# A change to a kernel

A Trainium2 kernel in raw Bass. Each change is traced through the code before it is run; then its result is given, and at the end why.

## The inputs

From the reference program:

~~~python
D_MODEL = 1024
BATCH = 1
SEQ = 512
DEPTH = 1
HEAD_DIM = 64
N_HEADS = D_MODEL // HEAD_DIM
N_HEADS_A = N_HEADS // 2
N_HEADS_B = N_HEADS - N_HEADS_A
DILATED_CONFIGS = ((128, 1), (512, 4), (2048, 16))
BLOCK = 128
KV_RANK = D_MODEL // 8
IDX_HEADS = 8
IDX_DIM = 64
IDX_SCALE = (IDX_HEADS * IDX_DIM) ** -0.5
TOPK_MAX = 256
D_FF = -(-8 * D_MODEL // (3 * 256)) * 256
EPS = 1e-6
SPLITS = (N_HEADS_A * HEAD_DIM, N_HEADS_A * HEAD_DIM, N_HEADS_A * HEAD_DIM,
          N_HEADS_B * HEAD_DIM, KV_RANK,
          IDX_HEADS * IDX_DIM, IDX_DIM, IDX_HEADS)
D_IN = sum(SPLITS)
D_MIX = 2 * D_MODEL
D_CONV = D_MIX // 2
D_LRU = D_MIX - D_CONV
CONV_GROUPS = 8
LRU_HEADS = 8
LRU_HEAD_DIM = D_LRU // LRU_HEADS
CONV_KERNEL = 31
SHORT_CONV = 4
LRU_C = 8.0
D_IN_2 = 3 * D_CONV + 2 * D_LRU
_drawn_inputs = setup_inputs
def setup_inputs(seed=0):
    out = dict(first_inputs(seed))
    for name, value in second_inputs(seed + 1).items():
        if name != "x":
            out[name + "_2"] = value
    return out
def setup_inputs(seed=0):
    import zlib
    import numpy as np
    out = dict(_drawn_inputs(seed))
    spreads = {}
    factors = {'b_ada': 3.321,
     'g_attn': 3.475,
     'kv_norm_g': 8.0,
     'g_ffn': 8.0,
     'dw_b_2': 6.475,
     'cln_g_2': 3.789,
     'cln_b_2': 8.0,
     'pw2_b_2': 7.011,
     'br_2': 46.048,
     'bi_2': 8.0}
    for name, (base, spread) in spreads.items():
        noise = np.random.default_rng([zlib.crc32(name.encode()), seed]).standard_normal(out[name].shape)
        drawn = base * np.exp(spread * noise) if base else spread * noise
        out[name] = __import__('jax').numpy.asarray(drawn.astype(out[name].dtype))
    for name, factor in factors.items():
        out[name] = (out[name] * factor).astype(out[name].dtype)
    return out
~~~

## The kernel

This version passes the check below. Parts that the changes do not touch are left out, as marked.

~~~python
from contextlib import ExitStack
import concourse.bass as bass
from concourse import mybir
F32 = mybir.dt.float32
F32R = mybir.dt.float32r
ALU = mybir.AluOpType
ACT = mybir.ActivationFunctionType
P = 128
T = 512
TT = T // P
D = 1024
KD = D // P
# ... lines 13 to 19 left out
NCOL = 256
CONV = 31
SHORT = 4
PADV, PADL = CONV - 1, SHORT - 1
# ... lines 24 to 26 left out
N_IN = len(W_IN_COLS)
C_OUT = N_IN
# ... lines 29 to 39 left out
ADA_PAIRS = ((0, 4), (1, 5), (2, 6), (3, 7))
# ... lines 41 to 85 left out
VECS = [("b_ada", 48), ("mod_b_2", 24), ("g_attn", 8), ("g_ffn", 8), ("g_final", 8), ("norm_g_2", 8),
        ("final_g_2", 8), ("cln_g_2", 8), ("cln_b_2", 8), ("pw2_b_2", 8), ("sc_b_2", 8), ("dw_b_2", 8),
        ("br_2", 8), ("bi_2", 8), ("lam_2", 8), ("sc_w_2", 32), ("pad", 48), ("dw_w_2", 248)]
VROW = {}
_at = 0
# ... lines 91 to 97 stand in the diff
        offset = [nc.sbuf_base + (-nc.sbuf_base) % 64]
        def fixed(name, shape, dt=F32, at=None):
            n = 4
            for s in shape[1:]:
                n *= s
            if at is None:
                at = offset[0]
                offset[0] += (n + 63) // 64 * 64
                assert offset[0] <= nc.sbuf_usable_end, (name, offset[0])
            return nc.alloc_sbuf_tensor_at(name, shape, dt, offset=at), at
        def sem(name):
            return ctx.enter_context(nc.semaphore(name))
        xT, _ = fixed("xT", [P, KD, T])
        act_hi, at_hi = fixed("act_hi", [P, KD, T], F32R)
        act_lo, at_lo = fixed("act_lo", [P, KD, T], F32R)
        w_stage = [fixed(f"w_stage{b}", [P, KD, NCOL])[0] for b in range(2)]
        w_hi = [fixed(f"w_hi{b}", [P, KD, NCOL], F32R)[0] for b in range(2)]
        w_lo = [fixed(f"w_lo{b}", [P, KD, NCOL], F32R)[0] for b in range(2)]
        tmp = [fixed(f"tmp{b}", [P, T])[0] for b in range(4)]
        rstd, _ = fixed("rstd", [P, T])
        ident, _ = fixed("ident_sb", [P, P])
        ones, _ = fixed("ones", [P, P])
        vcol, _ = fixed("vcol", [P, 512])
# ... lines 121 to 124 left out
        eps, _ = fixed("eps", [P, 1])
# ... lines 126 to 128 left out
        cols, _ = fixed("norm_columns", [P, 8, TT], at=at_negmax)
# ... lines 130 to 132 left out
        nothing, _ = fixed("nothing", [P, 8], at=at_expinv)
# ... lines 134 to 146 left out
        x_nat, _ = fixed("x_nat", [P, TT, D], at=at_qa)
# ... lines 148 to 171 left out
        x_sq, _ = fixed("x_squared", [P, TT, D], at=at_lo)
        ada_row = [ada_acc[o % 2][:, o // 2 % 2, :] for o in range(4)]
        wiT, _ = fixed("wiT", [P, T], at=at_comb[0])
        vrow, _ = fixed("vrow", [P, 4, P], at=at_wuv)
# ... lines 176 to 197 left out
        psum = ctx.enter_context(nc.psum_tensor("bank", [P, 8, 512], F32))
        bank = [psum[:, b, :] for b in range(8)]
# ... lines 200 to 208 left out
        s_vec = sem("vector_rows_loaded")
        s_x = [sem(f"x_loaded{t}") for t in range(TT)]
        s_late = sem("head_weights_loaded")
        s_lruw = sem("lru_weights_loaded")
        s_stage = [sem(f"w_stage_loaded{b}") for b in range(2)]
        s_hi = sem("w_hi_ready")
        s_lo = sem("w_lo_ready")
        s_wused = sem("w_used")
# ... lines 217 to 228 left out
        s_cact = sem("c_act_ready")
        s_vt = sem("vectors_turned")
        s_vcol = sem("vcol_ready")
        s_xt = sem("x_turned")
# ... lines 233 to 238 stand in the diff
        s_gsqused = sem("gained_squares_added")
        s_col = sem("column_sums_ready")
        s_mq = sem("second_mean_square_ready")
        s_diag = sem("diagonal_ready")
        s_diag1 = sem("second_diagonal_ready")
        s_spread = sem("rstd_spread")
# ... lines 245 to 251 left out
        s_acc = sem("in_acc_ready")
# ... lines 253 to 320 left out
        s_yclo = sem("yc_lo_ready")
        s_lam = sem("lam_step")
        s_lama = sem("lam_act")
        s_ot = sem("out_turned")
# ... lines 325 to 344 stand in the diff
            return (tmp + [rstd])[b][:].rearrange("p (s c) -> p s c", s=2)
        def ada_wait(engine, c):
            engine.wait_ge(s_ada[ADA_BUF[c]], 16 * ada_use(c))
        def w_cols(w, k0, kn, c0):
            return w.rearrange("(k p) c -> p k c", p=P)[:, k0:k0 + kn, bass.ds(c0, NCOL)]
        @block.sync
        def _(sp):
            def w_dma(n, src, half=None):
                b = n % 2 if half is None else half[0]
                if half is None:
                    if n >= 2:
                        sp.wait_ge(s_lo, n - 1)
                else:
                    sp.wait_ge(s_lo, n - 1)
                kn, cn = src.shape[1], src.shape[2]
                sp.dma_start(w_stage[b][:, 0:kn, 0:cn], src).then_inc(s_stage[b], 16)
            def ada_dma(c):
# ... lines 362 to 367 left out
                elif ADA_BUF[c] == 3:
                    sp.wait_ge(s_xt, KD)
                w, j = (a["w_ada"], c) if c < ADA1 else (a["mod_w_2"], c - ADA1)
                src = w.rearrange("(p t) c -> p t c", t=KD)[:, :, j * NCOL:(j + 1) * NCOL]
                sp.dma_start(ada_stage[c][:], src).then_inc(s_ada[ADA_BUF[c]], 16)
            sp.dma_start(c_sb[:, 0, :], a["c"].rearrange("o (p t) -> (o p) t", t=KD)).then_inc(s_c, 16)
            sp.dma_start(c_sb[:, 1, :], a["c_2"].rearrange("o (p t) -> (o p) t", t=KD)).then_inc(s_c, 16)
            sp.dma_start(ident[:], a["ident"]).then_inc(s_ident, 16)
            for t in range(TT):
                sp.dma_start(x_nat[:, t, :], a["x"][t * P:(t + 1) * P, :]).then_inc(s_x[t], 16)
# ... lines 378 to 397 left out
            for n in range(N_IN - 4):
                if ADA_FIRST + 4 + n < ADA_ATT:
                    ada_dma(ADA_FIRST + 4 + n)
                if n == 3:
                    sp.wait_ge(s_vt, 1)
# ... lines 403 to 419 left out
            with sp.Fori(2, KF // 2 + 2) as j:
# ... lines 421 to 423 left out
                sp.dma_start(ada2_stage[:], a["mod_w_2"].rearrange("(p t) c -> p t c", t=KD)[
                    :, :, bass.ds(j * NCOL + (ADA_LOOP - ADA1 - 2) * NCOL, NCOL)]).then_inc(s_adaloop, 16)
            def late_dma(b):
                c = ADA_LATE[b]
                w, j = (a["w_ada"], c) if c < ADA1 else (a["mod_w_2"], c - ADA1)
                sp.dma_start(late_stage[b][:], w.rearrange("(p t) c -> p t c", t=KD)[:, :, j * NCOL:(j + 1) * NCOL]).then_inc(
                    s_late_ada[b], 16)
            for n in range(12):
# ... lines 432 to 436 left out
                if n == 1:
                    sp.wait_ge(s_wused, C_DOWN)
# ... lines 439 to 453 left out
            for s in range(2 * TT):
                half, t = divmod(s, TT)
                cols = slice(half * D // 2, (half + 1) * D // 2)
                sp.wait_ge(s_on, s + 1)
                sp.dma_start(out[t * P:(t + 1) * P, cols], o_nat[:, t, cols]).then_inc(s_out, 16)
            sp.wait_ge(s_out, 16 * 2 * TT)
        @block.gpsimd
        def _(pool):
            def lo(n, b):
                pool.wait_ge(s_hi, n + 1)
                nc.gpsimd.tensor_tensor(w_lo[b][:], w_stage[b][:], w_hi[b][:].bitcast(F32),
                                        ALU.subtract).then_inc(s_lo, 1)
            slopes = [2.0 ** (-8.0 * (g + 1.0) / 16) for g in range(16)]
            def make_table(g):
# ... lines 468 to 475 left out
                m = nc.gpsimd.tensor_scalar(table[g % 4][:], dist[:], float(slopes[2 * h + kind]), 0.0, ALU.mult, ALU.add)
                if kind == 0:
                    m.then_inc(s_tabm, 1)
# ... lines 479 to 485 stand in the diff
                    make_table(0)
                    make_table(1)
                if n == C_OUT - 1:
# ... lines 489 to 492 left out
            for h in range(NH):
                make_table(NH + h)
                pool.wait_ge(s_tab, NH + h + 1)
                for i in range(TT):
# ... lines 497 to 502 left out
                    if i == 0:
                        nc.gpsimd.tensor_tensor(comb[s % 2][:, 0:n], t, causal[:, 0, :], ALU.add).then_inc(s_comb, 1)
                    else:
                        nc.gpsimd.tensor_tensor(comb[s % 2][:, 0:n], t, work[i][:], ALU.add).then_inc(s_comb, 1)
# ... lines 507 to 516 left out
            for p in range(KD // 2):
# ... lines 518 to 523 left out
                for k in (2 * p, 2 * p + 1):
                    pool.wait_ge(s_lhi, k + 1)
                    nc.gpsimd.tensor_tensor(lru_lo[:, k, 0:T], hidden[k % 2][:], lru_hi[:, k, :].bitcast(F32),
                                            ALU.subtract).then_inc(s_llo, 1)
# ... lines 528 to 531 left out
        def _(pe):
            def chunk_ready(n):
                pe.wait_ge(s_lo, n + 1)
            def normed_parts(j, k):
                pe.wait_ge(s_alo, KD * j + k + 1)
            def tile(dst, b, cols, n_k, rhs_hi, rhs_lo, first=True, last=True, wait=None, halfway=None):
# ... lines 538 to 547 left out
            def abreast(tiles, j, ks=range(KD)):
                for k in ks:
                    normed_parts(j, k)
                    for dst, b, cols, ready in tiles:
                        wh, wl = w_hi[b][:, k, cols], w_lo[b][:, k, cols]
                        pe.matmul(dst, wh, act_hi[:, k, :], start=(k == 0), stop=False)
                        pe.matmul(dst, wh, act_lo[:, k, :], start=False, stop=False)
                        mm = pe.matmul(dst, wl, act_hi[:, k, :], start=False, stop=(k == KD - 1))
                        if k == KD - 1:
                            mm.then_inc(ready, 1)
            def tile_tokens(dst, b, cols, t, wait=None):
# ... lines 559 to 582 left out
            def spread(more=None):
                pe.wait_ge(s_diag, TT * (norms[0] + 1))
                mm = pe.matmul(bank[4][:], ones[:], rstd[:], start=True, stop=True).then_inc(s_spread, 1)
                if more is not None:
                    pe.wait_ge(s_diag1, TT)
                    pe.matmul(bank[5][:], ones[:], more[:], start=True, stop=True).then_inc(s_spread1, 1)
# ... lines 589 to 606 left out
            def ada_rows(o):
# ... lines 608 to 611 left out
                for t in range(KD):
                    r = 32 * (t % 4)
                    mm = pe.matmul(bank[5 + o % 2][r:r + 1, 0:NCOL], c_act[:, 0, t:t + 1], ada_stage[c][:, t, :],
# ... lines 615 to 623 left out
            def ada_pair(j):
                ada_rows(2 * j)
                ada_rows(2 * j + 1)
                ada_turn(2 * j)
# ... lines 628 to 647 stand in the diff
            hi = lambda k: act_hi[:, k, :]
            lo = lambda k: act_lo[:, k, :]
            t_acc = [0]
            def acc_bank():
# ... lines 652 to 658 left out
            pairs = list(enumerate(PAIRS))
            def logits():
                if not pairs:
                    return
                p, (i, g) = pairs.pop(0)
# ... lines 664 to 671 left out
                for m in range(2):
                    half = slice(HD * m, HD * m + HD)
                    mm = pe.matmul(bank[logit_banks(p)[m]][:, 0:n], qiT[half, g, i * P:(i + 1) * P], kiT[half, 0:n],
                                   start=True, stop=True)
                mm.then_inc(s_lg, 1)
            ada_at = [ADA_FIRST]
            def ada_next(count):
                for _ in range(count):
# ... lines 680 to 686 stand in the diff
                    dst = [acc_bank()[:] for _ in range(4)]
# ... lines 688 to 695 stand in the diff
                    for tp in range(2):
                        dst = acc_bank()
                        for t in (2 * tp, 2 * tp + 1):
                            mm = tile_tokens(dst[:, (t % 2) * NCOL:(t % 2 + 1) * NCOL], b, slice(0, NCOL), t)
# ... lines 700 to 705 stand in the diff
                        if (n, m) == (2, 0):
                            pe.wait_ge(s_free, 4)
                            for t in range(TT):
                                mm = pe.transpose(bank[2][:, t * P:(t + 1) * P], ckvT[:, t * P:(t + 1) * P], ident[:])
                            mm.then_inc(s_ckvt, 1)
                        if (n, m) == (2, 1):
                            pe.wait_ge(s_free, 7)
                            for t in range(TT):
                                mm = pe.transpose(bank[3][:, t * 8:(t + 1) * 8], wiT[HD:HD + 8, t * P:(t + 1) * P],
                                                  ident[HD:HD + 8, HD:HD + 8])
# ... lines 716 to 792 left out
            def first_out(k):
# ... lines 794 to 796 left out
                b, cols = C_OUT % 2, slice(0, P)
# ... lines 798 to 857 left out
            for m2 in range(KD // 2):
                for g, (k0, kn) in enumerate(((0, 8), (8, 8), (16, 6))):
                    n = C_DOWN + 3 * m2 + g
                    pe.wait_ge(s_lo, n + 1)
                    for m in range(2):
# ... lines 863 to 865 left out
                        mm = tile(bank[t % 4][:], n % 2, slice(m * P, (m + 1) * P), kn,
                                  lambda k, k0=k0: ff_hi[:, k0 + k, :], lambda k, k0=k0: ff_lo[:, k0 + k, :],
                                  first=(g == 0), last=(g == 2))
# ... lines 869 to 882 left out
            with pe.Fori(1, KD // 2) as j:
                for q in range(2):
                    b = (C_IN2 + q) % 2
                    pe.wait_ge(s_lo, j * 2 + (C_IN2 + q + 1))
                    for m in range(2):
                        pe.wait_ge((s_sig, s_v)[q], j * 2 + (1 + m))
                        tile(bank[2 * q + m][:], b, slice(m * P, (m + 1) * P), KD, hi, lo).then_inc((s_i2acc, s_wused)[m], 1)
# ... lines 890 to 897 left out
            for slot in range(KD, C_LRU - C_IN2):
                n = C_IN2 + slot
                pe.wait_ge(s_lo, n + 1)
                for m in range(2):
# ... lines 902 to 906 left out
                    tile(bank[t % 4][:], n % 2, slice(m * P, (m + 1) * P), KD, hi, lo).then_inc((s_i2acc, s_wused)[m], 1)
# ... lines 908 to 910 left out
            def residual_tile(n0, t, rhs_hi, rhs_lo, free, ready):
                n = n0 + t // 2
                if t % 2 == 0:
                    pe.wait_ge(s_lo, n + 1)
                free(t)
                tile(bank[t % 4][:], n % 2, slice((t % 2) * P, (t % 2 + 1) * P), KD, rhs_hi, rhs_lo,
                     wait=ready if t == 0 else None).then_inc((s_racc, s_wused)[t % 2], 1)
# ... lines 918 to 920 left out
            for t in range(KD):
# ... lines 922 to 924 left out
                if t == MEAN_AFTER:
# ... lines 926 to 928 left out
                    pe.matmul(bank[5][:], ones[:], tmp[3][:], start=True, stop=True).then_inc(s_mean, 1)
# ... lines 930 to 934 left out
            with pe.Fori(0, 2) as j:
                for q in range(2):
                    b = (C_PW2 + q) % 2
                    pe.wait_ge(s_lo, j * 2 + (C_PW2 + q + 1))
                    for m in range(2):
                        pe.wait_ge(s_res, 3 * KD - 3 + 2 * q + m)
                        pe.wait_ge(s_yc, j * 4 + (2 * q + m + 1))
                        tile(bank[2 * q + m][:], b, slice(m * P, (m + 1) * P), KD,
                             lambda k: ln_hi[:, k, :], lambda k: ln_lo[:, k, :],
                             wait=(lambda k: pe.wait_ge(s_lnlo, k + 1)) if (q, m) == (0, 0) else None).then_inc((s_pacc, s_wused)[m], 1)
# ... lines 945 to 951 left out
            for s in range(2 * TT):
                half, t = divmod(s, TT)
# ... lines 954 to 957 left out
                for q in range(4):
                    k = 4 * half + q
                    mm = pe.transpose(bank[s % 4][:, q * P:(q + 1) * P], xT[:, k, t * P:(t + 1) * P], ident[:])
                mm.then_inc(s_ot, 1)
        @block.scalar
        def _(act):
            def hi_part(n, b, half):
                act.wait_ge(s_stage[b], half * 16 + 16)
# ... lines 966 to 987 stand in the diff
                j = norms[0]
                nc.scalar.activation(nothing[:, 4:5], eps[:, 0:1], ACT.Sqrt)
                for k in range(KD):
# ... lines 991 to 993 left out
                    nc.scalar.activation((tmp[k % 2] if k else rstd)[:], (src or xT)[:, k, :], ACT.Square).then_inc(s_sq, 1)
                    if gains:
                        if k >= 2:
                            act.wait_ge(s_gsqused, k - 1)
                        nc.scalar.activation(tmp[3 if k else 2][:], xT[:, k, :], ACT.Square, scale=col(gains, k)).then_inc(s_gsq, 1)
# ... lines 999 to 1001 left out
                nc.scalar.activation(cols[:, 0, :], bank[4][:, 0:TT], ACT.Sqrt, bias=eps[:, 0:1], scale=1.0 / D).then_inc(s_sd, 1)
                if gains:
                    act.wait_ge(s_mq, 1)
                    nc.scalar.activation(cols[:, 4, :], cols[:, 3, :], ACT.Sqrt, bias=eps[:, 0:1], scale=1.0 / D).then_inc(s_sd, 1)
# ... lines 1006 to 1015 left out
            for j in range(len(ADA_PAIRS)):
                for o in (2 * j, 2 * j + 1):
# ... lines 1018 to 1020 left out
                    nc.scalar.activation(ada_row[o % 4], bank[5 + o % 2][:, 0:NCOL], ACT.Copy).then_inc(s_rowsb, 1)
# ... lines 1022 to 1025 left out
            tiles = [0]
            firsts = [0]
            def arrived(n, last):
                if last:
                    act.wait_ge(s_wused, n + 1)
                else:
                    firsts[0] += 1
                    act.wait_ge(s_acc, firsts[0])
            def take(n, last, dst, src, scale=1.0):
                t = tiles[0]
                arrived(n, last)
                i = nc.scalar.activation(dst, src(bank[in_bank(t)]), ACT.Copy, scale=scale)
                tiles[0] += 1
                return i
            whole = lambda b: b[:]
            pairs = list(enumerate(PAIRS))
            def relus():
                if not pairs:
                    return
                p, (i, g) = pairs.pop(0)
                b, n = logit_banks(p)[0], P * (i + 1)
                act.wait_ge(s_lg, p + 1)
# ... lines 1048 to 1053 stand in the diff
                    take(n, False, qiT[:, 0, :], whole).then_inc(s_free, 1)
                    take(n, True, ckvT[:], whole).then_inc(s_free, 1)
                elif n == 2:
                    take(n, False, qiT[:, 3, :], whole).then_inc(s_free, 1)
                    act.wait_ge(s_ckvt, 1)
                    nc.scalar.activation(ckv[:].rearrange("p t r -> p (t r)"), bank[2][:], ACT.Copy).then_inc(s_ckvn, 1)
                    t = tiles[0]
                    arrived(n, True)
                    nc.scalar.activation(kiT[0:HD, :], bank[in_bank(t)][0:HD, :], ACT.Copy)
                    nc.scalar.activation(kiT[HD:P, :], bank[in_bank(t)][0:HD, :], ACT.Copy).then_inc(s_free, 1)
                    nc.scalar.activation(wiT[HD:HD + 8, :], bank[in_bank(t)][HD:HD + 8, :], ACT.Copy, scale=IDX_SCALE).then_inc(s_free, 1)
                    tiles[0] += 1
                    act.wait_ge(s_wiT, 1)
                    nc.scalar.activation(wi_sb[:].rearrange("p t h -> p (t h)"), bank[3][:, 0:TT * 8], ACT.Copy).then_inc(s_wi, 1)
                elif n >= 9:
                    if n == 9:
                        act.wait_ge(s_adaacc, ADA_ORD[ADA_ATT - 1] + 1)
                    for tp in range(2):
                        vs = slice((n - 9) * NCOL, (n - 8) * NCOL)
                        take(n, tp == 1, va[:, 2 * tp:2 * tp + 2, vs], lambda b: b[:].rearrange("p (t c) -> p t c", t=2)).then_inc(s_free, 1)
                else:
                    if n == 7:
                        act.wait_ge(s_adaacc, ADA_ORD[ADA_ATT - 1] + 1)
                    for m in range(2):
                        relus()
                        if n <= 4:
                            take(n, m == 1, qbT[:, 2 * (n - 3) + m, :], whole).then_inc(s_free, 1)
                        elif n <= 6:
                            take(n, m == 1, qaT[:, 2 * (n - 5) + m, :], whole, QSCALE).then_inc(s_free, 1)
# ... lines 1083 to 1089 stand in the diff
                if n == 6:
                    act.wait_ge(s_ckvt, 2)
                    nc.scalar.activation(ckvT[:], bank[4][:], ACT.Copy).then_inc(s_ckvT, 1)
            assert tiles[0] == N_IN_TILES
            def qlat_copy(h):
# ... lines 1095 to 1097 left out
                nc.scalar.activation(qlatT[h % 2][:], bank[2][:], ACT.Copy, scale=QSCALE).then_inc(s_qlT, 1)
# ... lines 1099 to 1104 left out
            def turned(v):
# ... lines 1106 to 1108 left out
                if kind == "A":
                    if v >= 2:
                        act.wait_ge(s_pv, through(v - 2))
                    nc.scalar.activation(pairT[v % 2][:, :, 0:i + 1, :].rearrange("p m k q -> p m (k q)"),
                                         psum[:, A_TURN[0]:A_TURN[1] + 1, 0:n], ACT.Copy).then_inc(s_pt, 2)
                else:
                    s = item(v)
                    act.wait_ge(s_pv, s - 2)
                    nc.scalar.activation(probsT[s % 3][:, 0:i + 1, :].rearrange("p k q -> p (k q)"),
                                         bank[B_TURN[s % 2]][:, 0:n], ACT.Copy).then_inc(s_pt, 1)
            qlat_copy(0)
            for tick in range(N_U + 10):
# ... lines 1121 to 1127 left out
                if 0 <= tick - 4 < N_A and UNITS[tick - 4][2] == TT - 1:
                    g = UNITS[tick - 4][1]
                    act.wait_ge(s_pv, through(tick - 4))
                    nc.scalar.activation(act_hi[:, g, :], bank[A_OUT[g % 2]][:], ACT.Copy).then_inc(s_mhi, 1)
                if N_A <= tick - 6 < N_U and UNITS[tick - 6][2] == TT - 1:
# ... lines 1133 to 1136 left out
                    nc.scalar.activation(olat[h % 2][:], bank[B_OUT[h % 2]][:], ACT.Copy).then_inc(s_oh, 1)
                if N_A <= tick - 9 < N_U and UNITS[tick - 9][2] == TT - 1:
# ... lines 1139 to 1141 left out
                    nc.scalar.activation(act_hi[half, 4 + h // 2, :], bank[3][half, :], ACT.Copy).then_inc(s_mhi, 1)
# ... lines 1143 to 1153 left out
            nc.scalar.activation(nothing[:, 4:5], eps[:, 0:1], ACT.Silu).then_inc(s_silu, 2)
            with act.Fori(0, KF // 2) as j:
                for q in range(2):
                    for m in range(2):
                        if q == 0:
                            act.wait_ge((s_guacc, s_wused)[m], j * 2 + (1, C_GU + 1)[m])
# ... lines 1160 to 1206 left out
            def lru_mult(p):
                for k in (2 * p, 2 * p + 1):
                    act.wait_ge(s_m, k + 1)
                    nc.scalar.activation(l_pad[:, k, 0:T], l_pad[:, k, 0:T], ACT.Sqrt).then_inc(s_mt, 1)
            def lru_high(p):
                for k in (2 * p, 2 * p + 1):
                    act.wait_ge(s_y, k + 1)
                    nc.scalar.activation(lru_hi[:, k, :], hidden[k % 2][:], ACT.Copy).then_inc(s_lhi, 1)
            act.wait_ge(s_lam, LAM_STEPS)
            for slot in range(KD, C_LRU - C_IN2):
                n = C_IN2 + slot
                dst, func, lead = ((l_pad, ACT.Copy, PADL), (lgate, ACT.Silu, 0), (cgate, ACT.Silu, 0))[(slot - KD) // 4]
                for m in range(2):
                    act.wait_ge(*((s_wused, n + 1) if m else (s_i2acc, slot + 1)))
# ... lines 1221 to 1236 left out
            nc.scalar.activation(tmp[2][:], bank[5][:], ACT.Copy, scale=1.0 / D).then_inc(s_mu, 1)
# ... lines 1238 to 1257 left out
            for s in range(2 * TT):
                half, t = divmod(s, TT)
                act.wait_ge(s_ot, s + 1)
                nc.scalar.activation(o_nat[:, t, half * 512:(half + 1) * 512], bank[s % 4][:], ACT.Copy).then_inc(s_on, 1)
        @block.vector
        def _(dve):
            V = nc.vector
            dve.memset(eps[:], EPS).then_inc(s_set, 1)
            dve.memset(ones[:], 1.0).then_inc(s_set, 1)
            dve.memset(fourths[:], 0.0).then_inc(s_set, 1)
            dve.wait_ge(s_set, 3)
            for r in range(0, P, 32):
                dve.memset(fourths[r:r + 1, :], 1.0).then_inc(s_set, 1)
# ... lines 1271 to 1276 stand in the diff
                late = ADA_LATE.index(c) if c in ADA_LATE else None
                acc = late_acc(late) if late is not None else ada_acc[ADA_ACC[o]]
                if t == 0:
                    if late is None:
# ... lines 1281 to 1284 left out
                src, w = (ada_stage[c] if late is None else late_stage[late])[:, t, :], c_act[:, 0 if c < ADA1 else 1, t:t + 1]
                part = bank[6][:, (t % 2) * NCOL:(t % 2 + 1) * NCOL]
# ... lines 1287 to 1290 left out
                if t < 2:
                    i = V.tensor_scalar(part, src, w, None, ALU.mult)
# ... lines 1293 to 1299 left out
            def add_squares(k, gained=False):
# ... lines 1301 to 1306 left out
                V.tensor_tensor(rstd[:], rstd[:], tmp[k % 2][:], ALU.add).then_inc(s_sqused, 1)
                if gained:
# ... lines 1309 to 1311 left out
                    V.tensor_tensor(tmp[2][:], tmp[2][:], tmp[3][:], ALU.add).then_inc(s_gsqused, 1)
# ... lines 1313 to 1317 left out
            def diagonal(dst, c, ready):
                for t in range(TT):
                    V.tensor_scalar(dst[:, t * P:(t + 1) * P], ident[:], cols[:, c, t:t + 1], None, ALU.mult).then_inc(ready, 1)
# ... lines 1321 to 1326 left out
            def rstd_columns_2():
# ... lines 1328 to 1331 left out
                V.tensor_tensor(cols[:, 3, :], cols[:, 2, :], bank[4][:, TT:2 * TT], ALU.mult).then_inc(s_mq, 1)
# ... lines 1333 to 1339 left out
            def normed(slot, shift, rstd):
                j = splits[0]
                splits[0] += 1
                for k in range(KD + 1):
                    if k < KD:
                        if k >= 2:
                            dve.wait_ge(s_alo, KD * j + k - 1)
                        V.scalar_tensor_tensor(tmp[k % 2][:], xT[:, k, :], scale1[:, slot, k:k + 1], rstd[:],
                                               ALU.mult, ALU.mult).then_inc(s_u, 1)
                    if k >= 1:
                        dve.wait_ge(s_ahi, KD * j + k)
                        V.scalar_tensor_tensor(act_lo[:, k - 1, :], tmp[(k - 1) % 2][:], modc(shift + k - 1),
                                               act_hi[:, k - 1, :].bitcast(F32), ALU.add, ALU.subtract).then_inc(s_alo, 1)
            sds[0] += 1
            dve.wait_ge(s_sd, sds[0])
            link(V.reciprocal(cols[:, 1, :], cols[:, 0, :]))
            dve.wait_ge(s_ident, 16)
# ... lines 1357 to 1368 stand in the diff
                V.scalar_tensor_tensor(scale1[:, slot, :], mod[:, sc:sc + KD], 1.0,
                                       vcol[:, VROW[gain]:VROW[gain] + KD], ALU.add, ALU.mult).then_inc(s_mod, 1)
            halves = lambda t, j: t[:, 0:2 * KD].rearrange("p (s k) -> p s k", s=2)[:, :, 2 * j:2 * j + 2]
            dve.wait_ge(s_spread, 1)
            dve.wait_ge(s_xTr, KD // 2)
            dve.wait_ge(s_xTo, KD // 2)
            splits[0] += 1
            for j in range(len(ADA_PAIRS)):
                ks = slice(2 * j, 2 * j + 2)
                dve.wait_ge(s_rowmm, 2 * j + 2)
                V.tensor_tensor(halves(mod, j), halves(bank[7], j), halves(vcol, j), ALU.add).then_inc(s_mod1, 1)
                dve.wait_ge(s_mod1, 2 * j + 1)
                V.scalar_tensor_tensor(scale1[:, 0, ks], mod[:, SC1 + 2 * j:SC1 + 2 * j + 2], 1.0,
                                       vcol[:, VROW["g_attn"] + 2 * j:VROW["g_attn"] + 2 * j + 2], ALU.add, ALU.mult).then_inc(s_mod1, 1)
                dve.wait_ge(s_mod1, 2 * j + 2)
                for k in (2 * j, 2 * j + 1):
                    if k >= 2:
                        dve.wait_ge(s_alo, k - 1)
                    V.scalar_tensor_tensor(tmp[k % 2][:], xT[:, k, :], scale1[:, 0, k:k + 1], bank[4][:],
                                           ALU.mult, ALU.mult).then_inc(s_u, 1)
                for k in (2 * j, 2 * j + 1):
# ... lines 1390 to 1395 stand in the diff
            def ada_more(count, chunks):
                for _ in range(count):
                    c, t = divmod(ada_done[0], ADA_ITEMS)
# ... lines 1399 to 1401 left out
            def score_sum(p, m):
                i, g = PAIRS[p]
                h, n, s = 2 * g + m, P * (i + 1), 2 * p + m
                src, w = bank[logit_banks(p)[m]][:, 0:n], wi_sb[:, i, h:h + 1]
                dve.wait_ge(s_relu, p + 1)
                if h == 0:
                    V.tensor_scalar(score[i][:], src, w, None, ALU.mult).then_inc(s_score, 1)
                else:
                    dve.wait_ge(s_score, s)
                    V.scalar_tensor_tensor(score[i][:], src, w, score[i][:], ALU.mult, ALU.add).then_inc(s_score, 1)
# ... lines 1412 to 1414 left out
            for t in range(TT):
                V.tensor_tensor_reduce(tmp[2][:, t * P:(t + 1) * P], ckv[:, t, :], ckv[:, t, :], 1.0, 0.0,
                                       ALU.mult, ALU.add, ckv_ss[:, 0, t:t + 1]).then_inc(s_ckv, 1)
# ... lines 1418 to 1456 left out
            V.tensor_tensor(mod[:, 16:2 * ADA_ATT], bank[7][:, 16:2 * ADA_ATT], vcol[:, 16:2 * ADA_ATT], ALU.add).then_inc(s_mod, 1)
            def least(s, n, t):
# ... lines 1459 to 1461 left out
                V.tensor_tensor_reduce(tmp[s % 2][:, 0:n], least_bank(s)[:, 0:n], t, 1.0, 3.0e38,
                                       ALU.add, ALU.min, negmax[:, s:s + 1]).then_inc(s_min, 1)
# ... lines 1464 to 1505 left out
            def residual(n0, gain, groups=1, gained=False, turn=0, between=0, chunks=()):
                r0 = added[0]
# ... lines 1508 to 1534 left out
            with dve.Fori(0, KF // 2) as j:
                dve.wait_ge(s_adaloop, j * 16 + 16)
                dve.wait_ge(s_adamm, j + ADA_DVE)
                for t in range(KD):
                    src, w = ada2_stage[:, t, :], c_act[:, 1, t:t + 1]
# ... lines 1540 to 1609 left out
            def convolve(count):
                for _ in range(min(count, len(taps) - taps_done[0])):
                    k, tap = taps[taps_done[0]]
                    src, w = v_pad[:, k, tap:tap + T], col("dw_w_2", 8 * tap + k)
# ... lines 1614 to 1630 left out
            def short_conv(p):
                for tap in range(SHORT):
                    for k in (2 * p, 2 * p + 1):
                        src = l_pad[:, k, tap:tap + T]
# ... lines 1635 to 1679 left out
            for k in range(KD):
                V.tensor_tensor(conv[:, k, :], conv[:, k, :], tmp[2][:], ALU.subtract).then_inc(s_cen, 1)
# ... lines 1682 to 1688 left out
            dve.wait_ge(s_spread, 4)
            t = VAR_AFTER + 1
            for k in range(KD + 1):
# ... lines 1692 to 1695 left out
                if k >= 1:
# ... lines 1697 to 1699 left out
                    V.tensor_tensor(ln_lo[:, k - 1, :], tmp[2 + (k - 1) % 2][:], ln_hi[:, k - 1, :].bitcast(F32), ALU.subtract).then_inc(s_lnlo, 1)
# ... lines 1701 to 1705 left out
            V.memset(nothing[:, 2:3], 0.0).then_inc(s_yc, 4)
            for k in range(KD):
                dve.wait_ge(*((s_wused, C_PW2 + k // 2 + 1) if k % 2 else (s_pacc, k // 2 + 1)))
                if k >= 2:
                    dve.wait_ge(s_yclo, k - 1)
                V.scalar_tensor_tensor(tmp[k % 2][:], bank[k % 4][:], col("pw2_b_2", k), cgate[:, k, :], ALU.add, ALU.mult).then_inc(s_yc, 1)
# ... lines 1712 to 1714 left out
                V.tensor_tensor(act_lo[:, k, :], tmp[k % 2][:], act_hi[:, k, :].bitcast(F32), ALU.subtract).then_inc(s_yclo, 1)
# ... lines 1716 to 1722 left out
            dve.wait_ge(s_spread, 5)
            for k in range(KD):
                V.scalar_tensor_tensor(xT[:, k, :], xT[:, k, :], col("final_g_2", k), bank[4][:], ALU.mult, ALU.mult).then_inc(s_xf, 1)
# ... lines 1726 to 1736 left out
def kernel(**inputs):
# ... lines 1738 to 1741 left out
    p, x = np.arange(P)[:, None], np.arange(T)[None, :]
    d = p + (T - P) - x
    held = ((d >= 0) & (d <= 128)).astype(int) + ((d >= 0) & (d % 4 == 0)) + ((d >= 0) & (d % 16 == 0))
    key = np.arange(P)[None, :]
    tables = {
        "dist": d.astype(np.float32),
        "maskA": np.where(held > 0, -np.log(np.maximum(held, 1)), BIG).astype(np.float32),
        "causal": np.stack([np.where(key > p, BIG, 0.0), np.where(key > p, -3.0e38, 3.0e38)], 1).astype(np.float32),
        "ident": np.eye(P, dtype=np.float32),
    }
    arrays, aps = {}, {}
    for name in _INS:
        v = np.ascontiguousarray(inputs[name])
        if v.ndim >= 3:
            v = v.reshape(v.shape[1:])
        elif name not in ("c", "c_2", "kv_norm_g"):
            v = v.reshape(-1)
# ... lines 1759 to 1764 stand in the diff
    out = nc.dram_tensor("out_0", (T, D), F32, kind="ExternalOutput").ap()
    build(nc, aps, out)
    r = run_bass_kernel_spmd(nc, [arrays], core_ids=[0])
    return r.results[0]["out_0"].reshape(_OUT)
~~~

## The check

Each version is built for the chip and then run in the instruction-level simulator with its race detector on. The run must end, and the outputs must be finite and agree with the reference within bounds. A version can fail by a data race, a semaphore race, a deadlock, NaN or inf, wrong values, a read of memory that it has not written, or a refusal by the build. The simulator fills memory that was never written with NaN and refuses most reads of bytes that still belong to an earlier tile.

## Change 1, to the kernel above

~~~diff
--- before.py
+++ after.py
@@ -91,7 +91,7 @@
 for _name, _n in VECS:
     VROW[_name] = _at
     _at += _n
-NVEC_DMAS = len(VECS) - 1 + 1
+X_BANK = (0, 1, 2, 3, 4, 7, 0, 1)
 SETS = 8
 def build(nc, a, out):
     with ExitStack() as ctx:
@@ -233,6 +233,9 @@
         s_xTr = sem("xT_ready")
         s_xTo = sem("xT_odd_ready")
         s_xsq = sem("x_squared")
+        s_xsqo = sem("x_odd_squared")
+        s_halfhi = sem("half_w_hi_ready")
+        s_halflo = sem("half_w_lo_ready")
         s_sq = sem("squares_ready")
         s_sqused = sem("squares_used")
         s_gsq = sem("gained_squares_ready")
@@ -325,20 +328,6 @@
         s_on = sem("out_copied")
         s_out = sem("out_stored")
         block = ctx.enter_context(nc.Block())
-        def vec_parts():
-            parts = []
-            for name, n in VECS:
-                if name == "pad":
-                    continue
-                src = a[name].rearrange("(r c) -> r c", c=P)
-                r0, done = VROW[name], 0
-                while done < n:
-                    tile, row = divmod(r0 + done, P)
-                    m = min(n - done, P - row)
-                    parts.append((vrow[row:row + m, tile, :], src[done:done + m, :]))
-                    done += m
-            assert len(parts) == NVEC_DMAS
-            return parts
         def ada_use(c):
             return ADA_BUF[:c + 1].count(ADA_BUF[c])
         def late_acc(b):
@@ -479,7 +468,7 @@
                     pool.wait_ge(s_tabm, h + 1)
                     m = nc.gpsimd.tensor_tensor(table[g % 4][:], table[g % 4][:], maskA[:], ALU.add)
                 m.then_inc(s_tab, 1)
-            for n in range(2, C_OUT + 2):
+            for n in (0, *range(3, C_OUT + 2)):
                 lo(n, n % 2)
                 if n == 5:
                     pool.wait_ge(s_const, 16 * NCONST)
@@ -628,20 +617,27 @@
                 ada_turn(2 * j + 1)
             pe.wait_ge(s_set, SETS)
             pe.wait_ge(s_ident, 16)
-            for t in range(TT):
-                pe.wait_ge(s_x[t], 16)
-            for k in range(KD):
-                if k >= 4:
-                    pe.wait_ge(s_xTr if k % 2 == 0 else s_xTo, (k - 4) // 2 + 1)
-                for t in range(TT):
-                    mm = pe.transpose(bank[k % 4][:, t * P:(t + 1) * P], x_nat[:, t, k * P:(k + 1) * P], ident[:])
-                mm.then_inc(s_xt, 1)
-            pe.wait_ge(s_diag, TT)
-            pe.matmul(bank[4][:], ones[:], rstd[:], start=True, stop=True).then_inc(s_spread, 1)
-            pe.wait_ge(s_vec, 16 * NVEC_DMAS)
+            pe.wait_ge(s_vec, 16)
             for q, rows in enumerate(VROWS):
                 mm = pe.transpose(bank[6][:, q * P:q * P + rows], vrow[0:rows, q, :], ident[0:rows, 0:rows])
             mm.then_inc(s_vt, 1)
+            def x_turn(k, t):
+                return pe.transpose(bank[X_BANK[k]][:, t * P:(t + 1) * P], x_nat[:, t, k * P:(k + 1) * P], ident[:])
+            for t in range(TT):
+                pe.wait_ge(s_x[t], 16)
+                for k in range(6):
+                    mm = x_turn(k, t)
+                    if t == TT - 1:
+                        mm.then_inc(s_xt, 1)
+            for k in (6, 7):
+                pe.wait_ge(s_xTr if k % 2 == 0 else s_xTo, 1)
+                for t in range(TT):
+                    mm = x_turn(k, t)
+                mm.then_inc(s_xt, 1)
+            pe.wait_ge(s_xTr, 3)
+            pe.wait_ge(s_diag, TT)
+            pe.matmul(bank[4][:], ones[:], rstd[:], start=True, stop=True).then_inc(s_spread, 1)
+            pe.wait_ge(s_xTo, 3)
             pe.wait_ge(s_vcol, 3)
             pe.wait_ge(s_cact, 1)
             ada_pair(0)
@@ -680,7 +676,10 @@
                     ada_products(ada_at[0])
                     ada_at[0] += 1
             for n in range(N_IN):
-                chunk_ready(n)
+                if n == 2:
+                    pe.wait_ge(s_halflo, 1)
+                else:
+                    chunk_ready(n)
                 b = n % 2
                 if n == 0:
                     chunk_ready(1)
@@ -688,8 +687,10 @@
                     for j in range(len(ADA_PAIRS)):
                         if j + 1 < len(ADA_PAIRS):
                             ada_pair(j + 1)
-                        abreast([(dst[0], 0, slice(0, P), s_acc), (dst[1], 0, slice(P, 2 * P), s_wused),
-                                 (dst[2], 1, slice(P, 2 * P), s_acc), (dst[3], 1, slice(0, P), s_wused)], 0, (2 * j, 2 * j + 1))
+                        first = [(dst[0], 0, slice(0, P), s_acc), (dst[1], 0, slice(P, 2 * P), s_wused)]
+                        second = [(dst[2], 1, slice(P, 2 * P), s_acc), (dst[3], 1, slice(0, P), s_wused)]
+                        for tiles in ((first + second,) if j + 1 < len(ADA_PAIRS) else (first, second)):
+                            abreast(tiles, 0, (2 * j, 2 * j + 1))
                 elif n == 1:
                     pass
                 elif n >= 9:
@@ -700,6 +701,8 @@
                         mm.then_inc((s_acc, s_wused)[tp], 1)
                 else:
                     for m in range(2):
+                        if (n, m) == (2, 1):
+                            chunk_ready(n)
                         tile(acc_bank()[:], b, slice(m * P, (m + 1) * P), KD, hi, lo,
                              halfway=logits if n >= 3 else None).then_inc((s_acc, s_wused)[m], 1)
                         ada_next(ADA_AFTER.get(t_acc[0] - 1, 0))
@@ -966,22 +969,23 @@
                 if not isinstance(n, int) or n >= 2:
                     act.wait_ge(s_wused, n - 1)
                 nc.scalar.activation(w_hi[b][:], w_stage[b][:], ACT.Copy).then_inc(s_hi, 1)
+            nc.scalar.dma_start(vrow[:], a["vecs"].rearrange("(q r) c -> r q c", r=P)).then_inc(s_vec, 16)
             act.wait_ge(s_c, 32)
             nc.scalar.activation(c_act[:], c_sb[:], ACT.Silu).then_inc(s_cact, 1)
-            for n, (dst, src) in enumerate(vec_parts()):
-                nc.scalar.dma_start(dst, src).then_inc(s_vec, 16)
             act.wait_ge(s_set, SETS)
-            for t in range(TT):
+            nc.scalar.activation(nothing[:, 4:5], eps[:, 0:1], ACT.Sqrt)
+            act.wait_ge(s_vt, 1)
+            nc.scalar.activation(vcol[:, 0:208], bank[6][:, 0:208], ACT.Copy).then_inc(s_vcol, 1)
+            nc.scalar.activation(vcol[:, 256:504], bank[6][:, 256:504], ACT.Copy).then_inc(s_vcol, 1)
+            for t in range(0, TT, 2):
                 act.wait_ge(s_x[t], 16)
                 nc.scalar.activation(x_sq[:, t, :], x_nat[:, t, :], ACT.Square, accum_out=cols[:, 7, t:t + 1]).then_inc(s_xsq, 1)
-            act.wait_ge(s_xsq, TT)
+            act.wait_ge(s_xsq, TT // 2)
+            act.wait_ge(s_xsqo, TT // 2)
             nc.scalar.activation(cols[:, 0, :], cols[:, 7, :], ACT.Sqrt, bias=eps[:, 0:1], scale=1.0 / D).then_inc(s_sd, 1)
             for k in range(0, KD, 2):
                 act.wait_ge(s_xt, k + 1)
-                nc.scalar.activation(xT[:, k, :], bank[k % 4][:], ACT.Copy).then_inc(s_xTr, 1)
-            act.wait_ge(s_vt, 1)
-            nc.scalar.activation(vcol[:, 0:208], bank[6][:, 0:208], ACT.Copy).then_inc(s_vcol, 1)
-            nc.scalar.activation(vcol[:, 256:504], bank[6][:, 256:504], ACT.Copy).then_inc(s_vcol, 1)
+                nc.scalar.activation(xT[:, k, :], bank[X_BANK[k]][:], ACT.Copy).then_inc(s_xTr, 1)
             norms = [0]
             def squares(ready, src=None, gains=None, between=None):
                 norms[0] += 1
@@ -1048,6 +1052,10 @@
                 nc.scalar.activation(psum[:, b:b + 2, 0:n], psum[:, b:b + 2, 0:n], ACT.Relu).then_inc(s_relu, 1)
             for n in range(N_IN):
                 if n == 0:
+                    act.wait_ge(s_stage[0], 32)
+                    act.wait_ge(s_wused, 1)
+                    nc.scalar.activation(w_hi[0][:, :, 0:P], w_stage[0][:, :, 0:P], ACT.Copy).then_inc(s_halfhi, 1)
+                    nc.scalar.activation(w_hi[0][:, :, P:NCOL], w_stage[0][:, :, P:NCOL], ACT.Copy).then_inc(s_hi, 1)
                     take(n, False, qiT[:, 1, :], whole).then_inc(s_free, 1)
                     take(n, True, qiT[:, 2, :], whole).then_inc(s_free, 1)
                 elif n == 1:
@@ -1083,7 +1091,8 @@
                         else:
                             take(n, m == 1, kaT[:, 2 * (n - 7) + m, :], whole).then_inc(s_free, 1)
                         relus()
-                hi_part(n + 2, n % 2, (n + 2) // 2)
+                if n:
+                    hi_part(n + 2, n % 2, (n + 2) // 2)
                 if n == 4:
                     act.wait_ge(s_ckv, TT)
                     nc.scalar.activation(ckv_ss[:, 1, :], ckv_ss[:, 0, :], ACT.Sqrt, bias=eps[:, 0:1], scale=1.0 / P).then_inc(s_ckvsd, 1)
@@ -1271,6 +1280,12 @@
             dve.memset(bank[5][:, 0:NCOL], 0.0).then_inc(s_set, 1)
             assert SETS == 8
             dve.wait_ge(s_set, SETS)
+            dve.wait_ge(s_vcol, 2)
+            dve.memset(bank[6][:, 0:NCOL], 0.0).then_inc(s_vcol, 1)
+            for t in range(1, TT, 2):
+                dve.wait_ge(s_x[t], 16)
+                V.tensor_tensor_reduce(x_sq[:, t, :], x_nat[:, t, :], x_nat[:, t, :], 1.0, 0.0,
+                                       ALU.mult, ALU.add, cols[:, 7, t:t + 1]).then_inc(s_xsqo, 1)
             steps = [0]
             def ada_step(c, t):
                 o = ADA_ORD[c]
@@ -1357,12 +1372,10 @@
             diagonal(rstd, 1, s_diag)
             for k in range(1, KD, 2):
                 dve.wait_ge(s_xt, k + 1)
-                V.tensor_copy(xT[:, k, :], bank[k % 4][:]).then_inc(s_xTo, 1)
-            for n in range(2):
-                dve.wait_ge(s_hi, n + 1)
-                V.tensor_tensor(w_lo[n][:], w_stage[n][:], w_hi[n][:].bitcast(F32), ALU.subtract).then_inc(s_lo, 1)
-            dve.wait_ge(s_vcol, 2)
-            V.memset(bank[6][:, 0:NCOL], 0.0).then_inc(s_vcol, 1)
+                V.tensor_copy(xT[:, k, :], bank[X_BANK[k]][:]).then_inc(s_xTo, 1)
+            dve.wait_ge(s_hi, 2)
+            dve.wait_ge(s_lo, 1)
+            V.tensor_tensor(w_lo[1][:], w_stage[1][:], w_hi[1][:].bitcast(F32), ALU.subtract).then_inc(s_lo, 1)
             nm = [0]
             def fold(gain, sc, slot):
                 nm[0] += 1
@@ -1390,6 +1403,11 @@
                     dve.wait_ge(s_ahi, k + 1)
                     V.scalar_tensor_tensor(act_lo[:, k, :], tmp[k % 2][:], modc(SH1 + k),
                                            act_hi[:, k, :].bitcast(F32), ALU.add, ALU.subtract).then_inc(s_alo, 1)
+            dve.wait_ge(s_halfhi, 1)
+            V.tensor_tensor(w_lo[0][:, :, 0:P], w_stage[0][:, :, 0:P], w_hi[0][:, :, 0:P].bitcast(F32), ALU.subtract).then_inc(s_halflo, 1)
+            dve.wait_ge(s_hi, 3)
+            V.tensor_tensor(w_lo[0][:, :, P:NCOL], w_stage[0][:, :, P:NCOL], w_hi[0][:, :, P:NCOL].bitcast(F32),
+                            ALU.subtract).then_inc(s_lo, 1)
             nm[0] += 1
             V.memset(nothing[:, 5:6], 0.0).then_inc(s_mod, 2)
             ada_done = [0]
@@ -1759,6 +1777,11 @@
         if name == "dw_w_2" or name == "sc_w_2":
             v = v.reshape(-1)
         tables[name] = v
+    vecs = np.zeros((512, P), np.float32)
+    for name, n in VECS:
+        if name != "pad":
+            vecs[VROW[name]:VROW[name] + n] = tables.pop(name).reshape(n, P)
+    tables["vecs"] = vecs
     for name, v in tables.items():
         arrays[f"in_{name}"] = v
         aps[name] = nc.dram_tensor(f"in_{name}", v.shape, F32, kind="ExternalInput").ap()
~~~

### Trace

1. The diff, hunk by hunk:
 - `NVEC_DMAS` goes and `X_BANK = (0, 1, 2, 3, 4, 7, 0, 1)` arrives.
 - `s_xsqo`, `s_halfhi` and `s_halflo` are added; `vec_parts` is removed.
 - Pool: `lo` runs for n = 0, 3, 4, ... in place of 2, 3, ...
 - PE head: vector transposes into bank 6 come first, then x transposes t-outer over six banks, then k = 6, 7.
 - PE n = 2 waits on `s_halflo`; the last `abreast` is split in two; `chunk_ready(2)` moves to m = 1.
 - ACT: one `vrow` DMA, earlier `vcol` copies, even-t squares, `X_BANK` reads, chunk 2's high part in two halves at the top of n = 0.
 - DVE: earlier bank 6 memset, odd-t squares, chunk 1's low part, chunk 2's low part in halves.
 - Host: packed `vecs` of [512, 128].

2. Does the packing agree with the columns? Thirteen entries have 8 rows: 48 + 24 + 104 + 32 = 208. The pad of 48 reaches 256, and 248 more reaches 504. The ACT copies are 0:208 and 256:504, and `vecs` has 512 rows, zeros elsewhere. `dw_w_2` has 31 * 1024 = 248 * 128 values. The rearrangement puts row q*128 + r at `vrow[r, q, :]`, which the transposes read. One DMA adds 16, and PE waits for 16. This agrees.

3. Bank 6: PE's transposes increment `s_vt`, ACT waits `s_vt` 1, copies twice into `s_vcol`, and DVE waits `s_vcol` 2 before `memset(bank[6])`, making 3. PE waits 3 before `ada_pair(0)`. Cycle test: PE needs ident, set and the ACT-issued DMA; ACT needs `s_c`, SETS and `s_vt`; DVE has already issued its SETS memsets. No cycle.

4. x transposes. At t = 3, `s_xt` rises 1..6 for k = 0..5 in PE order. ACT waits k + 1 for k = 0, 2, 4, 6 and DVE for 1, 3, 5, 7. k = 6 overwrites bank 0 after `s_xTr >= 1`, which is ACT's copy of k = 0. k = 7 overwrites bank 1 after `s_xTo >= 1`, DVE's copy of k = 1. Bank 4 is rewritten by the spread matmul after `s_xTr >= 3`, so k = 4 has been read. Bank 7 is freed by `s_xTo >= 3`, k = 5. The first product in banks 0 to 3 is behind `s_alo`, and DVE produces that only after `s_xTr` and `s_xTo` reach 4. The banks are ordered.

5. Squares: ACT writes x_sq and `cols[:, 7]` for t = 0, 2, DVE for t = 1, 3, each after its `s_x[t]`. ACT waits 2 on each semaphore before the Sqrt reads column 7. DVE later writes `act_lo`, over the same bytes, behind `s_sd`, which follows those waits. Both inputs of the DVE reduction are in SBUF at partition 0, and this operation already appears for `ckv`. Closed.

6. Split `abreast`: for k = 6, 7 the order becomes dst0, dst1, then dst2, dst3. `s_acc` and `s_wused` still rise dst0, dst1, dst2, dst3. `s_wused >= 1` marks dst1's last product; the Trainium skill says matmuls complete in program order, so every read of `w_hi[0]` and `w_lo[0]` for chunk 0 has ended. ACT's overwrite of `w_hi[0]` is ordered, and DVE's write of `w_lo[0]` follows through `s_halfhi`.

7. First `s_lo` values. Pool does chunk 0: `s_hi >= 1`, then `s_lo` 0 to 1. DVE does chunk 1 after `s_hi >= 2` and `s_lo >= 1`: 1 to 2. The explicit wait makes that pair a chain. The stage DMA for chunk 2 waits `s_lo >= 1`, chunk 0's stage reader; chunk 3's waits `s_lo >= 2`. Both are right.

8. Next values. Chunk 2's increment comes from DVE: `dve.wait_ge(s_hi, 3)`, a subtract, `.then_inc(s_lo, 1)`. Chunk 3's comes from Pool, directly after `lo(0)` in its loop: `pool.wait_ge(s_hi, n + 1)`, so 4, then a subtract and `.then_inc(s_lo, 1)`. Is Pool's increment held behind DVE's? `s_hi` 4 comes from ACT's `hi_part(3, 1, 1)` after the takes of n = 0 and n = 1. It waits `s_stage[1] >= 32`, satisfied through `s_lo >= 2`, and `s_wused >= 2`, reached when dst3 finishes. Those takes wait only for `s_acc` and `s_wused` of the first four tiles.

9. Could the four tiles themselves depend on DVE's chunk 2? They need `s_alo` up to 8, and DVE issues that before `dve.wait_ge(s_halfhi, 1)`. They use chunks 0 and 1 only. Thus no edge runs from DVE's third increment to Pool's fourth. With DVE delayed, `s_lo` goes 2 to 3 by Pool's chunk 3.

10. Who waits on 3? PE at (2, 1): `chunk_ready(2)` is `s_lo >= 3`, before reading `w_lo[0][:, :, P:NCOL]`. The earlier `s_halflo` wait covers only columns 0:P. The DMA of chunk 4 into `w_stage[0]` also waits `s_lo >= 3`, and it overwrites bytes that DVE's two half subtracts read. PE's wait can be met by either engine's increment. In the version before, Pool alone issued chunk 2 and every later one, so its queue fixed the order; the change removed that.

11. Later trips: Pool's `lo(4)` needs `s_hi` 5, whose high part needs chunk 4's stage DMA and `s_wused >= 3`, and PE's chunk 2 then stands on the same ambiguous wait. A middle trip such as n = 8 has Pool alone incrementing. The defect is confined to the third and fourth increments.

12. How likely is the wrong order in time? After `s_halfhi` DVE has two subtracts of 1,024 elements per partition. ACT must do the second half, four copies of 512, and a copy of 2,048, and then Pool subtracts 2,048. DVE normally finishes well first, so values probably come out right. The lack of an ordering remains.

13. Weighing: the packing, banks and squares close, and no deadlock appeared. What remains is one counter incremented by DVE and Pool with no edge between them, while PE and the sync queue wait for the exact value 3. The possible data race on `w_lo[0]` is a consequence of that wait passing early. The forecast is that the race detector reports the semaphore; a pass would require it to judge only the observed order.

Verdict before the run: it fails with a semaphore race (chance of passing: 18 in 100).

### Result

The version failed with a semaphore race.

~~~text
SemaphoreRace: Pool (I-512) increments semaphore 113:w_lo_ready from 3 to 4 and is not ordered after PE (I-1038)'s wait for it >= 3, which can be met by DVE (I-6153) (incremented it to 3) and also by this update: on hardware the wait may pass after either.
~~~

## Trying a fix

Steps 8 to 10 found it: DVE (I-6153) takes `s_lo` to 3 for chunk 2, and Pool (I-512) takes it to 4 for chunk 3 with no edge after that increment or after the wait for 3 of PE (I-1038). Pool's own wait for 3 before `lo(3, 1)` supplies the edge.

~~~diff
--- before.py
+++ after.py
@@ -470,4 +470,6 @@
                 m.then_inc(s_tab, 1)
             for n in (0, *range(3, C_OUT + 2)):
+                if n == 3:
+                    pool.wait_ge(s_lo, 3)
                 lo(n, n % 2)
                 if n == 5:
~~~

Pool's fourth increment now follows all three that a wait for 3 counts, so the PE and sync waits are both covered, and every later increment is Pool's alone. No cycle appears: DVE's third increment needs `s_hi` 3 and the first products, which use chunks 0 and 1 only. The remaining risk is a race elsewhere that this report hid, likely in the reordered head or in a left-out line; the printed bank and buffer reuse appears ordered. Chance of passing: 86 in 100.

The patched version passed the check.

The pass confirms that Pool's wait for 3 removes the reported race and builds no deadlock; the patched version was not run on a chip. The patch cures the fault. It gives up only the freedom of Pool's chunk 3 subtract to start before the vector engine finishes chunk 2. The forecast's "every later increment is Pool's alone" rests in part on left-out lines. No other place to mend shows in the printed lines.

## Why change 1 failed

`s_lo` counts finished low parts without saying whose. An increment that a wait did not count is safe when it is ordered after that wait or after the increments that the wait counted.

In the kernel before, Pool issued chunks 2 and 3 in turn. The vector engine made only counts 1 and 2, for chunks 0 and 1, and PE waited for both before the products that let chunk 2's high part start.

A chip could be harmed: with the vector engine late between its two half subtracts, PE could read chunk 0's `w_lo[0][:, :, P:NCOL]` (not run).

The trace in hindsight. The forecast was right. Steps 8 to 10 decided it. The counts hold on recounting: 208 and 504 vector rows, `s_stage[1]` 32, `s_wused` 2, halves of 1,024 elements. Step 4 rests on a left-out line for `acc_bank` when it places the first products in banks 0 to 3. Step 12's "DVE normally finishes well first" is a guess about time that agrees with the order in the message. The result settles step 13's doubt: the checker judges possible orders too.

To carry over. When one increment of a counted semaphore moves to another engine, check each wait for the earlier count against the next increment by the old engine. That increment is safe when it is ordered after the wait or after the increments that the wait counts, directly or through other edges. Otherwise the wait can pass on the wrong increment.
